# A change to a kernel

A Trainium2 kernel in raw Bass. Each change is traced through the code before it is run; then its result is given, and at the end why.

## The inputs

From the reference program:

~~~python
D_MODEL = 1024
BATCH = 1
SEQ = 256
DEPTH = 2
HEAD_DIM = 64
RWKV_DIM = 3 * D_MODEL // 8
CONV_DIM = D_MODEL // 4
ATTN_DIM = D_MODEL - RWKV_DIM - CONV_DIM
RWKV_HEADS = RWKV_DIM // HEAD_DIM
CONV_GROUPS = CONV_DIM // HEAD_DIM
ATTN_HEADS = ATTN_DIM // HEAD_DIM
DECAY_LORA = 32
ICLR_LORA = 32
VRES_LORA = 16
GATE_LORA = 64
RWKV_IN = 3 * RWKV_DIM + DECAY_LORA + ICLR_LORA + GATE_LORA
CONV_IN = 3 * CONV_DIM
ATTN_IN = 3 * ATTN_DIM
N_IN = RWKV_IN + CONV_IN + ATTN_IN
CONV_WIDTH = 3
DILATED_PATTERNS = ((128, 1), (512, 4), (2048, 16))
ATTN_BLOCK = 128
DIL_SPAN = ATTN_BLOCK * 16
ROPE_THETA = 10000.0
D_FF = 3584
N_EXPERTS = 8
TOP_K = 2
MOE_BLOCK = 128
N_DENSE = (DEPTH + 1) // 2
N_MOE = DEPTH // 2
NORM_EPS = 1e-6
GN_EPS = 64e-5
kernel_name = 'hybrid_rwkv7_shortconv_dilatedattn_moe'
~~~

The reference program's inputs, by name, type and shape:

~~~text
x: float32 [1, 256, 1024]
mix_norm: float32 [2, 1024]
w_in: float32 [2, 1024, 3200]
tshift_mu: float32 [2, 1280]
vres_w_in: float32 [1, 1024, 16]
vres_mu: float32 [1, 16]
vres_v0: float32 [1, 384]
vres_v2: float32 [1, 16, 384]
decay_w0: float32 [2, 384]
decay_w2: float32 [2, 32, 384]
iclr_a0: float32 [2, 384]
iclr_a2: float32 [2, 32, 384]
gate_g2: float32 [2, 64, 384]
k_k: float32 [2, 384]
k_a: float32 [2, 384]
r_k: float32 [2, 6, 64]
ln_x_w: float32 [2, 384]
ln_x_b: float32 [2, 384]
conv_w: float32 [2, 3, 256]
conv_out_norm: float32 [2, 4, 64]
q_norm: float32 [2, 64]
k_norm: float32 [2, 64]
attn_out_norm: float32 [2, 6, 64]
w_o: float32 [2, 1024, 1024]
ffn_norm: float32 [2, 1024]
dense_wg: float32 [1, 1024, 3584]
dense_wu: float32 [1, 1024, 3584]
dense_wd: float32 [1, 3584, 1024]
router: float32 [1, 1024, 8]
moe_wg: float32 [1, 8, 1024, 3584]
moe_wu: float32 [1, 8, 1024, 3584]
moe_wd: float32 [1, 8, 3584, 1024]
~~~

## The kernel

This version passes the check below. Parts that the changes do not touch are left out, as marked.

~~~python
from collections import namedtuple
from contextlib import ExitStack
import numpy as np
import concourse.bass as bass
from concourse import mybir
F32 = mybir.dt.float32
F32R = mybir.dt.float32r
I32 = mybir.dt.int32
U32 = mybir.dt.uint32
U8 = mybir.dt.uint8
ALU = mybir.AluOpType
ACT = mybir.ActivationFunctionType
AX = mybir.AxisListType
P = 128
D = 1024
T = 256
L = 2
KT = D // P
RW = 384
NRT = RW // P
HEADS = 6
HD = 64
# ... lines 23 to 25 left out
NE = 8
C = 64
NC = T // C
CW = 512
NJ = F // CW
# ... lines 31 to 34 left out
PIECE = HALF // 2
PIECES = 4
TAIL = N_IN // CW
TAIL_COLS = N_IN + VRES - TAIL * CW
NORM_EPS = 1e-6
GN_EPS = 64e-5
DECAY = float(np.exp(-0.5))
SEL_ROWS = 12
SEL_STEP = 32
SEL_GROUPS = (3, 2)
# ... lines 45 to 51 left out
N_CONST = _at
# ... lines 53 to 59 left out
N_PARAM = _at
SEATS = tuple({"A": P, "B": C}[kind] for kind in "BABABAAB")
FULL = SEATS.count(P)
# ... lines 63 to 75 left out
        at, n = CONST_COLS[name]
# ... lines 77 to 90 left out
    seen = np.zeros((T, T))
# ... lines 92 to 97 left out
    place, at = np.zeros(NE), {P: 0, C: FULL}
# ... lines 99 to 120 left out
def decoder_trunk(nc, x, consts, masks, params, lora, vres_v2, w_in, w_tail, w_o, dense_wg, dense_wu, dense_wd,
                  router, gains, moe_wg, moe_wu, moe_wd, out):
    with ExitStack() as ctx:
        def sem(name):
# ... lines 125 to 130 stand in the diff
        spare = ctx.enter_context(nc.sbuf_tensor("spare", [P, EXTRA], F32))
        flag = ctx.enter_context(nc.sbuf_tensor("flag", [P, 1], I32))
        order_id = ctx.enter_context(nc.sbuf_tensor("order_id", [P, NE], I32))
        to_row = [ctx.enter_context(nc.sbuf_tensor(f"to_row{n}", [P, 1], U32)) for n in range(2)]
        w_hi = ctx.enter_context(nc.sbuf_tensor("w_hi", [P, PIECES, PIECE], F32R))
        w_lo = ctx.enter_context(nc.sbuf_tensor("w_lo", [P, PIECES, PIECE], F32R))
        acts_hi = ctx.enter_context(nc.sbuf_tensor("acts_hi", [P, KT * T], F32R))
        acts_lo = ctx.enter_context(nc.sbuf_tensor("acts_lo", [P, KT * T], F32R))
        with nc.sbuf_tensor("da", [P, 8 * T], F32R) as da:
            da_hi, da_lo = da[:, 0:4 * T], da[:, 4 * T:8 * T]
        late = ctx.enter_context(nc.sbuf_tensor("late", [P, HALF], F32))
        psum = ctx.enter_context(nc.psum_tensor("bank", [P, 8, 512], F32))
        bank = [psum[:, b, :] for b in range(8)]
        h_hi, h_lo = (a[:, :].rearrange("p (k t) -> p k t", k=KT) for a in (acts_hi, acts_lo))
# ... lines 145 to 149 left out
            def take(self, n):
                a = self.at
                self.at += n
                assert self.at <= self.size, (self.at, self.size)
                return self.ap[:, a:a + n]
        keep = Region(arena[:, :], ARENA)
# ... lines 156 to 160 left out
        xT = keep.take(KT * T).rearrange("p (k t) -> p k t", k=KT)
        hT = keep.take(KT * T).rearrange("p (k t) -> p k t", k=KT)
        small = keep.take(320)
        rms, eps, gn_eps = small[:, 300:302], small[:, 302:303], small[:, 303:304]
# ... lines 165 to 168 left out
        pT = keep.take(22 * T).rearrange("p (k t) -> p k t", k=22)
        v_att = keep.take(2 * RW).rearrange("p (b n) -> p b n", b=2)
        v_first = keep.take(NRT * T).rearrange("p (i t) -> p i t", i=NRT)
# ... lines 172 to 177 stand in the diff
        inv_w, a_gate, tmp1, tmp2 = [g.rearrange("p (i t) -> p i t", i=NRT) for g in gram]
        g_gate = keep.take(NRT * T).rearrange("p (i t) -> p i t", i=NRT)
# ... lines 180 to 184 left out
        head_rn = keep.take(T)
# ... lines 186 to 243 left out
        pv_tok = small[:, 208:208 + 2 * VRES].rearrange("p (b n) -> p b n", b=2)
# ... lines 245 to 250 stand in the diff
            if j == NJ - 1:
                return acts_hi[:, 0:4 * T], acts_lo[:, 0:4 * T]
            return da_hi, da_lo
        def const(name, rows=P):
            at, n = CONST_COLS[name]
            return cst[0:rows, at:at + n]
        def param(l, name, i=0):
            at = l * N_PARAM + PARAM_COLS[name][0] + i
            return prm[:, at:at + 1]
        def spread(ap, n):
            return ap.rearrange("p (a m) -> p a m", a=1).to_broadcast([ap.shape[0], n, ap.shape[1]])
# ... lines 262 to 295 left out
        x_in = sem("x_in")
# ... lines 297 to 299 left out
        params_in = sem("params_in")
# ... lines 301 to 304 left out
        pc_free = sem("pc_free")
        x_turned = sem("x_turned")
        x_kept = sem("x_kept")
        x_left = sem("x_left")
        warm_set = sem("warm_set")
        sq_ready = sem("sq_ready")
# ... lines 311 to 317 stand in the diff
        conv_ready = sem("conv_ready")
# ... lines 319 to 325 left out
        rn_ready = sem("rn_ready")
        h_ready = sem("h_ready")
        unit_done = sem("unit_done")
        pv_kept = sem("pv_kept")
        unit_kept = sem("unit_kept")
# ... lines 331 to 396 left out
        wo_done = sem("wo_done")
# ... lines 398 to 403 stand in the diff
        da_low = sem("da_low")
        x_ffn = sem("x_ffn")
# ... lines 406 to 435 left out
        dn_done = sem("dn_done")
# ... lines 437 to 440 left out
        CHUNKS = (4, 5, 6, 2, 0, 1, 3)
# ... lines 442 to 455 left out
        SPLIT_IN = (4, 5, 2, 0, 1)
# ... lines 457 to 465 left out
        DENSE0 = 4 * len(SPLIT_IN) + KT
# ... lines 467 to 481 left out
        ORDER = [("g", 0), ("u", 0)]
# ... lines 483 to 501 left out
        slot_of, count_of, before = [], [], []
# ... lines 503 to 514 left out
        PER_E = len(EXPERT)
# ... lines 516 to 518 left out
        PIECES_E = 2 * PER_E
# ... lines 520 to 526 left out
        place_of = {key: i for i, key in enumerate(ORDER)}
# ... lines 528 to 546 left out
        def half_cols(slot):
# ... lines 548 to 554 stand in the diff
        TURN_BANKS = (2, 3, 4, 5)
# ... lines 556 to 638 left out
        def _(pool):
            pool_steps = [0]
            def then(ins):
                pool_steps[0] += 1
                ins.then_inc(pool_step, 1)
                pool.wait_ge(pool_step, pool_steps[0])
# ... lines 645 to 667 left out
            for l in range(L):
# ... lines 669 to 676 left out
                for n, mask in ((1, "strict"), (3, "incl")):
                    pool.tensor_tensor(by_six(gram[n]), by_six(gram[n]), spread(const(mask), 2 * HEADS),
                                       ALU.mult).then_inc(raw_masked, 1)
# ... lines 680 to 685 stand in the diff
                pool.indirect_dma_start(out, bass.IndirectOffsetOnAxis(index[:, :], 0), rows, None,
                                        compute_op=ALU.add).then_inc(rows_out, 16)
                pool.wait_ge(rows_out, 16 * (done + 1))
# ... lines 689 to 707 left out
        def _(pe):
# ... lines 709 to 724 left out
            def three(out_, a_hi, a_lo, b_hi, b_lo, first, final, **kw):
                pe.matmul(out_, a_hi, b_hi, start=first, stop=False, **kw)
                pe.matmul(out_, a_hi, b_lo, start=False, stop=False, **kw)
                return pe.matmul(out_, a_lo, b_hi, start=False, stop=final, **kw)
            def high_first(out_, weight_hi, weight_lo, hi, lo, low, first):
                if low:
                    pe.matmul(out_, weight_hi, lo, start=False, stop=False, skip_group_check=True)
                else:
                    pe.matmul(out_, weight_hi, hi, start=first, stop=False, skip_group_check=True)
                    pe.matmul(out_, weight_lo, hi, start=False, stop=False, skip_group_check=True)
# ... lines 735 to 747 stand in the diff
                pe.wait_ge(ms_ready, n + 1)
                for b in range(2):
                    last = mm(bank[SUM_BANKS[n]][:, T + b * P:T + (b + 1) * P], rms[:, b:b + 1].to_broadcast([P, P]), ident)
                last.then_inc(rn_ready, 1)
# ... lines 752 to 768 left out
            def head_spread(n, n_tiles, banks):
                pe.wait_ge(hs_root, n + 1)
                for t in by_group(n, n_tiles):
                    g = group_of(n, t)
                    at = (t // 2 if n % 2 else t % 2) * T
                    rows = slice(SEL_STEP * g, SEL_STEP * g + SEL_ROWS)
                    ins = mm(bank[banks[g]][:, at:at + T], selout[rows, t, :], head_rn[rows, :])
                    if last_of_group(n, t, n_tiles):
                        ins.then_inc(hs_bc, 1)
            def project(l, place, kind, n, first, final, u):
# ... lines 779 to 793 left out
                for k in range(KT):
# ... lines 795 to 800 stand in the diff
                                     k == 0, k == KT - 1)
                    elif kind == "cm":
                        c0 = n % 4 * P
                        last = mm(b[:, 0:T], w[:, c0:c0 + P], hT[:, k, :], k == 0, k == KT - 1)
                    else:
                        wide = P + VRES if l else P
# ... lines 807 to 812 stand in the diff
                        seen = max(bank_place(l, us0 + i)[2] for i in range(len(mine)))
                        if seen:
                            pe.wait_ge(unit_kept, UNIT0[l] + seen)
# ... lines 816 to 832 stand in the diff
                            o = bank[b][:, at:at + T]
# ... lines 834 to 844 stand in the diff
# ... lines 845 to 1121 left out
            def turn_output(l):
                pe.wait_ge(on_ready, l + 1)
                pe.wait_ge(o_ready, HEADS * l + HEADS)
                for i in range(NRT):
                    for b in range(2):
                        at = i % 2 * T + b * P
                        last = pe.transpose(bank[(4, 3)[i // 2]][:, at:at + P],
# ... lines 1129 to 1138 stand in the diff
                    pe.wait_ge(inputs_in, 16 * N_INPUTS)
                    lora_products(l, (("w", (4, 5)), ("a", (6, 7))))
                def lora_g():
                    pe.wait_ge(lora_kept, LORA0[l] + 1)
                    lora_products(l, (("g", (4, 5)),))
                def lora_v():
                    if l:
# ... lines 1146 to 1152 stand in the diff
                    if ch in TOGETHER:
# ... lines 1154 to 1176 left out
                for j in range(4):
# ... lines 1178 to 1182 left out
                    else:
# ... lines 1184 to 1208 stand in the diff
                                        if low:
                                            pe.wait_ge(h_low, KT + 1)
# ... lines 1211 to 1226 stand in the diff
                            last_ = three_w(bank[4 + dt // 2][:, dt % 2 * T:dt % 2 * T + T],
                                            w_hi[:, q, ws], w_lo[:, q, ws],
# ... lines 1229 to 1232 left out
                    def down(j, pieces=range(4)):
                        pe.wait_ge(da_low, j + 1)
                        for q in pieces:
                            pe.wait_ge(lo_ready, DENSE0 + 4 * place_of[("d", j)] + q + 1)
                            down_piece(j, q, range(KT)).then_inc(pc_free, 1)
                    def last_down():
                        down(NJ - 1, range(0, 2))
                        pe.wait_ge(lo_ready, DENSE0 + PIECES_E)
# ... lines 1241 to 1257 stand in the diff
                        if kind == "d" and j == NJ - 1:
# ... lines 1259 to 1455 left out
        def _(act):
            steps = [0]
            def then(ins):
                steps[0] += 1
                ins.then_inc(act_step, 1)
                act.wait_ge(act_step, steps[0])
            def copy(o, i, **kw):
# ... lines 1463 to 1469 stand in the diff
                    n = halves[("in", l, ch, q // 2)]
                    if q % 2 == 0:
                        act.wait_ge(ring_in[slot_of[n]], count_of[n])
                    act.wait_ge(pc_free, IN0[l, ch] + q + 1)
                    copy(w_hi[:, q, :], ring[:, slot_of[n], q % 2 * PIECE:(q % 2 + 1) * PIECE]).then_inc(hi_ready, 1)
            def split_out(l, i):
# ... lines 1476 to 1478 left out
                act.wait_ge(pc_free, WO0[l] + i + 1)
                copy(w_hi[:, i % 4, :], ring[:, slot_of[n], k % 2 * PIECE:(k % 2 + 1) * PIECE]).then_inc(hi_ready, 1)
            def keep_rows(hf):
                act.wait_ge(pe_turned, hf + 1)
                for b in range(2):
                    act.activation(hT[:, 4 * hf + 2 * b:4 * hf + 2 * b + 2, :].rearrange("p k t -> p (k t)"), bank[ROWS_BANKS[hf][b]][:, :], ACT.Square,
# ... lines 1485 to 1526 stand in the diff
                act.activation(head_rn[rows, :], head_rn[rows, :], ACT.Sqrt).then_inc(hs_root, 1)
            def keep_unit(l, kind, n):
# ... lines 1529 to 1535 left out
                else:
                    if l:
                        copy(pv_tok[:, n, :], b[:, P:P + VRES]).then_inc(pv_kept, 1)
                    ins = copy(v_att[:, n, 2 * P:3 * P], b[:, 0:P])
                ins.then_inc(unit_kept, 1)
            def keep_pair(l, ch, kind, n):
# ... lines 1542 to 1548 stand in the diff
                    src = bank[banks[i // 2]][:, i % 2 * T:i % 2 * T + T]
# ... lines 1550 to 1658 left out
            def dense_split(kind, j, pieces=range(4)):
                for q in pieces:
                    n = halves[(kind, 0, j, q // 2)]
                    if q % 2 == 0:
                        act.wait_ge(ring_in[slot_of[n]], count_of[n])
                    act.wait_ge(pc_free, DENSE0 + 4 * place_of[(kind, j)] + q + 1)
                    copy(w_hi[:, q, :], ring[:, slot_of[n], q % 2 * PIECE:(q % 2 + 1) * PIECE]).then_inc(
                        hi_ready, 1)
            def split(kind, j, seen, pieces=range(4)):
                for q in pieces:
# ... lines 1669 to 1672 left out
                    act.wait_ge(pc_free, seen.pieces + (MOE0 + c + 1))
                    raw = slot_tile(seen.slots[h])[:, c % 2 * PIECE:(c % 2 + 1) * PIECE]
                    copy(w_hi[:, q, :], raw).then_inc(hi_ready, 1)
# ... lines 1676 to 1692 stand in the diff
                act.activation(sq_qk, pT[:, 16:22, :], ACT.Square).then_inc(qk_sq, 1)
# ... lines 1694 to 1730 left out
                if l:
                    act.dma_start(gain_rows, gains).then_inc(gain_in, 16)
                    for hf in range(2):
                        keep_rows(hf)
# ... lines 1735 to 1760 stand in the diff
                        dense_high(j - 1)
                        dense_split("u", j)
# ... lines 1763 to 1877 left out
        def _(dve):
            steps = [0]
            def then(ins):
                steps[0] += 1
                ins.then_inc(dve_step, 1)
                dve.wait_ge(dve_step, steps[0])
# ... lines 1884 to 1886 left out
            def split_in(l, ch, pieces=range(4)):
                for q in pieces:
                    n = halves[("in", l, ch, q // 2)]
                    dve.wait_ge(hi_ready, IN0[l, ch] + q + 1)
                    TT(w_lo[:, q, :], ring[:, slot_of[n], q % 2 * PIECE:(q % 2 + 1) * PIECE],
                       w_hi[:, q, :].bitcast(F32), ALU.subtract).then_inc(lo_ready, 1)
            def split_out(l, i):
# ... lines 1894 to 1896 left out
                TT(w_lo[:, i % 4, :], ring[:, slot_of[n], k % 2 * PIECE:(k % 2 + 1) * PIECE],
                   w_hi[:, i % 4, :].bitcast(F32), ALU.subtract).then_inc(lo_ready, 1)
# ... lines 1899 to 1941 stand in the diff
                then(TS(t_[0:rows, :, 0:1], p_[0:rows, :, 0:1], -1.0, None, ALU.mult))
                then(TT(t_[0:rows, :, 1:T], p_[0:rows, :, 0:T - 1], p_[0:rows, :, 1:T], ALU.subtract))
                for i in range(n):
                    o = p_[0:rows, i, :] if o_ is None else o_
                    ins = STT(o, t_[0:rows, i, :], mu(i)[0:rows, :], p_[0:rows, i, :], ALU.mult, ALU.add)
                return ins
# ... lines 1948 to 1954 stand in the diff
                    return dve.copy_predicated(by_six(ap), spread(mask, 6), by_six(bank[b][:, 0:QUAD]))
# ... lines 1956 to 2107 left out
            def dense_split(kind, j, pieces=range(4)):
                for q in pieces:
                    n = halves[(kind, 0, j, q // 2)]
                    dve.wait_ge(hi_ready, DENSE0 + 4 * place_of[(kind, j)] + q + 1)
                    TT(w_lo[:, q, :], ring[:, slot_of[n], q % 2 * PIECE:(q % 2 + 1) * PIECE],
                       w_hi[:, q, :].bitcast(F32), ALU.subtract).then_inc(lo_ready, 1)
            def split(kind, j, seen, pieces=range(4)):
                for q in pieces:
                    c = 4 * place_of[(kind, j)] + q
                    dve.wait_ge(hi_ready, seen.pieces + (MOE0 + c + 1))
                    raw = slot_tile(seen.slots[c // 2])[:, c % 2 * PIECE:(c % 2 + 1) * PIECE]
# ... lines 2119 to 2142 stand in the diff
                for i in range(6):
                    last = STT(pT[:, 16 + i, :], pT[:, 16 + i, :], param(l, "q_g" if i < 3 else "k_g"),
# ... lines 2145 to 2147 left out
                dve.wait_ge(unit_kept, kept(l, "cm", 9))
# ... lines 2149 to 2218 left out
                for j in range(4):
                    if j < 3:
                        dve.wait_ge(wo_done, 3 * l + j + 1)
                    else:
                        dve.wait_ge(pc_free, PIECES + WO0[l] + KT)
                    two = xT[:, 2 * j:2 * j + 2, :]
                    TT(two, two, bank[WO_BANKS[j]][:, :].rearrange("p (k t) -> p k t", k=2), ALU.add).then_inc(
# ... lines 2226 to 2236 stand in the diff
                        for i in range(2):
                            cs = slice(i * 512, (i + 1) * 512)
                            last = TT(dense_act[:, cs], dense_sil[:, cs], bank[2 + i][:, :], ALU.mult)
                        last.then_inc(da_ready, 1)
                    def dense_low(j):
# ... lines 2242 to 2248 stand in the diff
                        if j > 1:
# ... lines 2250 to 2265 stand in the diff
                return ap.rearrange("p (b e) -> p b e", b=2)
            sel, logits, first, second, cand, gates = (cols(16 * n) for n in range(6))
# ... lines 2268 to 2523 left out
~~~

## The check

Each version is built for the chip and then run in the instruction-level simulator with its race detector on. The run must end, and the outputs must be finite and agree with the reference within bounds. A version can fail by a data race, a semaphore race, a deadlock, NaN or inf, wrong values, a read of memory that it has not written, or a refusal by the build. The simulator fills memory that was never written with NaN and refuses most reads of bytes that still belong to an earlier tile.

## Change 1, to the kernel above

~~~diff
--- before.py
+++ after.py
@@ -125,6 +125,10 @@
             return ctx.enter_context(nc.semaphore(name))
         ring = ctx.enter_context(nc.sbuf_tensor("ring", [P, SLOTS, HALF], F32))
         ARENA = 26220
+        RAW_AT = N_CONST + L * N_PARAM + L * RW + RW + KT * NE + 2 * KT * T + 320 + 22 * T + 2 * RW + NRT * T + NRT * NC * (C + 1)
+        with nc.sbuf_tensor("raw_pad", [P, RAW_AT], F32), nc.sbuf_tensor("raw_hi", [P, KT, T], F32R) as raw_hi, \
+                nc.sbuf_tensor("raw_lo", [P, KT, T], F32R) as raw_lo:
+            u_hi, u_lo = raw_hi[:, :, :], raw_lo[:, :, :]
         arena = ctx.enter_context(nc.sbuf_tensor("arena", [P, ARENA], F32))
         mask8 = ctx.enter_context(nc.sbuf_tensor("mask8", [P, 12 * C], U8))
         EXTRA = 3072
@@ -172,6 +176,7 @@
         w65 = keep.take(NRT * NC * (C + 1)).rearrange("p (i c t) -> p i c t", i=NRT, c=NC)
         QUAD = 2 * NRT * C
         ALL = 2 * QUAD
+        assert keep.at == RAW_AT
         grams = keep.take(4 * ALL)
         gram = [grams[:, n * ALL:(n + 1) * ALL] for n in (0, 2, 1, 3)]
         k_grams = grams[:, 2 * ALL:4 * ALL].rearrange("p (s e u x) -> p e u s x", s=2, e=2, u=2)
@@ -245,6 +250,8 @@
         dense = Region(arena[:, phase:ARENA], ARENA - phase)
         dense_sil = dense.take(4 * T)
         dense_act = dense.take(4 * T)
+        dense_z = dense.take(4 * T)
+        dense_rn = dense.take(T)
         assert dense.at <= 22 * T + 2 * RW
         mask_in = sq_qk.rearrange("p k t -> p (k t)")[:, 0:12 * C]
         def da_parts(j):
@@ -311,7 +318,6 @@
         ss_ready = sem("ss_ready")
         ms_ready = sem("ms_ready")
         rt_ready = sem("rt_ready")
-        eps_set = sem("eps_set")
         conv_squared = sem("conv_squared")
         conv_kept = sem("conv_kept")
         conv_root = sem("conv_root")
@@ -398,6 +404,10 @@
         wo_added = sem("wo_added")
         h_high = sem("h_high")
         h_low = sem("h_low")
+        u_high = sem("u_high")
+        u_low = sem("u_low")
+        z_done = sem("z_done")
+        sil_scaled = sem("sil_scaled")
         ds_done = sem("ds_done")
         da_ready = sem("da_ready")
         da_high = sem("da_high")
@@ -548,7 +558,9 @@
             return slot_tile(slot).rearrange("p (k c) -> p k c", k=KT // 2)
         def half_rows(slot):
             return slot_tile(slot).rearrange("p (i c) -> p i c", i=2)
-        SUM_BANKS = (7, 5, 3, 5)
+        SUM_BANKS = (7, 5, 7, 5)
+        RAW_CHUNKS = (4, 5)
+        DENSE_PLACE = (0, 6, 7, 3, 4, 5, 1, 2)
         WO_BANKS = (0, 1, 6, 7)
         TURN_AT = 2
         ROWS_BANKS = ((2, 3), (4, 0))
@@ -680,6 +692,11 @@
                 convolution(l)
                 pool.wait_ge(tt_done, 10 * l + 10)
                 pool.memset(y_cross[0:C, 0:RW], 0.0).then_inc(yc_zero, 1)
+                if l == 0:
+                    for j in range(NJ):
+                        pool.wait_ge(ds_done, j + 1)
+                        sil = dense_sil.rearrange("p (q t) -> p q t", q=4)
+                        pool.tensor_tensor(sil, sil, spread(dense_rn, 4), ALU.mult).then_inc(sil_scaled, 1)
             def add_rows(index, rows, seen, done):
                 pool.wait_ge(gate_ready, seen.pairs + 1)
                 pool.wait_ge(yg_kept, seen.outs + 2)
@@ -735,13 +752,11 @@
             def keep_awake(b, products):
                 for _ in range(products):
                     mm(bank[b][:, 0:T], ident, cst[:, 0:T])
-            def sum_squares(n, k, frees=0):
+            def sum_squares(n, k):
                 pe.wait_ge(sq_ready, KT * (n - 1) + k + 1)
                 for b in range(2):
                     last = pe.matmul(bank[SUM_BANKS[n]][:, b:b + 1], hT[:, k, b * P:(b + 1) * P], ones[:, 0:1],
                                      start=k == b == 0, stop=k == KT - 1, skip_group_check=True)
-                    if frees and b == 0:
-                        last.then_inc(pc_free, frees)
                 if k == KT - 1:
                     last.then_inc(ss_ready, 1)
             def spread_rms(n):
@@ -795,6 +810,8 @@
                     w = half_cols(slot_of[ns[k // 4]])[:, k % 4, :]
                     if first and ch in SPLIT_IN and k % 2 == 0:
                         pe.wait_ge(lo_ready, IN0[l, ch] + k // 2 + 1)
+                    if kind == "vb" and k == n == 0:
+                        pe.wait_ge(h_ready, KT * (l + 1))
                     if ch in SPLIT_IN:
                         ws = slice(k % 2 * CW + n % 4 * P, k % 2 * CW + (n % 4 + 1) * P)
                         last = three(b[:, 0:T], w_hi[:, k // 2, ws], w_lo[:, k // 2, ws], h_hi[:, k, :], h_lo[:, k, :],
@@ -807,6 +824,7 @@
                         last = mm(b[:, 0:wide], hT[:, k, n * P:(n + 1) * P], w[:, 0:wide], k == 0, k == KT - 1)
                 last.then_inc(unit_done, 1)
             def project_together(l, ch, mine, us0, hooks):
+                hi, lo = (u_hi, u_lo) if ch in RAW_CHUNKS else (h_hi, h_lo)
                 for q in range(PIECES):
                     pe.wait_ge(lo_ready, IN0[l, ch] + q + 1)
                     if q == 0:
@@ -816,17 +834,19 @@
                     for i in range(2):
                         k = 2 * q + i
                         if ch == CHUNKS[0] and k == 0:
-                            pe.wait_ge(h_high, KT * 2 * l + 1)
+                            pe.wait_ge(u_high, KT * l + 1)
                             for low in range(2):
                                 if low:
-                                    pe.wait_ge(h_low, KT * 2 * l + 1)
+                                    pe.wait_ge(u_low, KT * l + 1)
                                 for m, (kind, n) in enumerate(mine):
                                     b, at, _ = bank_place(l, us0 + m)
                                     high_first(bank[b][:, at:at + T], w_hi[:, q, n % 4 * P:(n % 4 + 1) * P],
-                                               w_lo[:, q, n % 4 * P:(n % 4 + 1) * P], h_hi[:, k, :], h_lo[:, k, :],
+                                               w_lo[:, q, n % 4 * P:(n % 4 + 1) * P], hi[:, k, :], lo[:, k, :],
                                                low, m % 2 == 0)
                             continue
                         if ch == CHUNKS[0]:
+                            pe.wait_ge(u_low, KT * l + k + 1)
+                        if ch == 2:
                             pe.wait_ge(h_low, KT * 2 * l + k + 1)
                         for m, (kind, n) in enumerate(mine):
                             b, at, _ = bank_place(l, us0 + m)
@@ -834,11 +854,11 @@
                             first, final = k == 0 and m % 2 == 0, k == KT - 1
                             if kind == "cm":
                                 ws = slice(i * CW + n % 4 * P, i * CW + (n % 4 + 1) * P)
-                                last = three(o, w_hi[:, q, ws], w_lo[:, q, ws], h_hi[:, k, :], h_lo[:, k, :],
+                                last = three(o, w_hi[:, q, ws], w_lo[:, q, ws], hi[:, k, :], lo[:, k, :],
                                              first, final, skip_group_check=True)
                             else:
                                 ws, hs = slice(i * CW + 2 * P, i * CW + 4 * P), slice(n * P, (n + 1) * P)
-                                last = three(o, h_hi[:, k, hs], h_lo[:, k, hs], w_hi[:, q, ws], w_lo[:, q, ws],
+                                last = three(o, hi[:, k, hs], lo[:, k, hs], w_hi[:, q, ws], w_lo[:, q, ws],
                                              first, final, skip_group_check=True)
                     last.then_inc(pc_free, 1)
                     if q in hooks:
@@ -1129,10 +1149,14 @@
                                             o_tok[:, b, 2 * i:2 * i + 2, :].rearrange("p h d -> p (h d)"), ident)
                 last.then_inc(ot_done, 1)
             for l in range(L):
-                if l == 0:
-                    spread_rms(0)
-                    keep_awake(6, 4)
                 us = units(l)
+                def sums_of_first():
+                    if l:
+                        pe.wait_ge(x_ffn, 4)
+                        for k in range(KT):
+                            sum_squares(2, k)
+                def spread_first():
+                    spread_rms(2 * l)
                 def lora_wa():
                     pe.wait_ge(hs_used, 2 * l + 1)
                     pe.wait_ge(lora_act, l + 1)
@@ -1146,7 +1170,8 @@
                         pe.wait_ge(lora_kept, LORA0[l] + 2)
                         pe.wait_ge(vres_shifted, l)
                         lora_products(l, (("v", (6, 7)),))
-                HOOKS = {2: {1: lambda: head_spread(2 * l, 6, (5, 6, 7))}, 0: {1: lora_wa, 2: lora_g, 3: lora_v}}
+                HOOKS = {4: {1: sums_of_first, 2: spread_first},
+                         2: {1: lambda: head_spread(2 * l, 6, (5, 6, 7))}, 0: {1: lora_wa, 2: lora_g, 3: lora_v}}
                 for u, unit in enumerate(us):
                     ch = CHUNKS[unit[0]]
                     at = unit[1:3]
@@ -1184,25 +1209,24 @@
                         last.then_inc(pc_free, 2)
                     if j and l:
                         turn_rows(j - 1)
-                    elif j:
-                        sum_squares(1, 2 * j - 2)
-                        sum_squares(1, 2 * j - 1)
+                    elif j >= 2:
+                        sum_squares(1, 2 * j - 4)
+                        sum_squares(1, 2 * j - 3)
                 if l:
                     turn_rows(3)
                     keep_awake(7, 5)
                 else:
-                    sum_squares(1, KT - 2)
-                    sum_squares(1, KT - 1)
-                    keep_awake(2, 1)
-                    spread_rms(1)
-                    keep_awake(2, 3)
+                    pe.wait_ge(wo_added, 2)
                     def columns(kind, j):
                         if j:
-                            pe.wait_ge(ds_done if kind == "g" else da_ready, j)
+                            pe.wait_ge(z_done if kind == "g" else da_ready, j)
+                        if kind == "u" and j == 0:
+                            pe.wait_ge(wo_added, 4)
                         for q in range(4):
                             pe.wait_ge(lo_ready, DENSE0 + 4 * place_of[(kind, j)] + q + 1)
                             for i in range(2):
                                 k = 2 * q + i
+                                at = DENSE_PLACE[k]
                                 if kind == "g" and j == k == 0:
                                     pe.wait_ge(h_high, KT + 1)
                                     for low in range(2):
@@ -1211,16 +1235,21 @@
                                         for t in range(4):
                                             ws = slice(t * P, (t + 1) * P)
                                             high_first(bank[t // 2][:, t % 2 * T:t % 2 * T + T], w_hi[:, q, ws],
-                                                       w_lo[:, q, ws], h_hi[:, k, :], h_lo[:, k, :], low, t % 2 == 0)
+                                                       w_lo[:, q, ws], h_hi[:, at, :], h_lo[:, at, :], low, t % 2 == 0)
                                     continue
                                 if kind == "g" and j == 0:
                                     pe.wait_ge(h_low, KT + k + 1)
                                 for t in range(4):
                                     ws = slice(i * CW + t * P, i * CW + (t + 1) * P)
                                     last_ = three_w(bank[(0 if kind == "g" else 2) + t // 2][:, t % 2 * T:t % 2 * T + T],
-                                                    w_hi[:, q, ws], w_lo[:, q, ws], h_hi[:, k, :], h_lo[:, k, :],
+                                                    w_hi[:, q, ws], w_lo[:, q, ws], h_hi[:, at, :], h_lo[:, at, :],
                                                     k == 0 and t % 2 == 0, k == KT - 1)
                             last_.then_inc(pc_free, 1)
+                            if kind == "g" and j == 0 and q == 1:
+                                for k in range(4, KT):
+                                    sum_squares(1, k)
+                            if kind == "g" and j == 0 and q == 2:
+                                spread_rms(1)
                     def down_piece(j, q, dts):
                         for dt in dts:
                             ws = slice(dt * P, (dt + 1) * P)
@@ -1241,17 +1270,9 @@
                         for r in range(4):
                             for q in range(2, 4):
                                 last_ = down_piece(NJ - 1, q, (2 * r, 2 * r + 1))
-                            last_.then_inc(dn_done, 1)
-                            if r >= 2:
-                                sum_squares(2, 2 * r - 4)
-                                sum_squares(2, 2 * r - 3)
-                        sum_squares(2, 4, 2)
-                        sum_squares(2, 5)
-                        sum_squares(2, 6)
-                        sum_squares(2, 7)
-                        keep_awake(1, 1)
-                        spread_rms(2)
-                        keep_awake(1, 2)
+                            if r < 3:
+                                last_.then_inc(dn_done, 1)
+                        last_.then_inc(pc_free, 2)
                     def three_w(*a):
                         return three(*a, skip_group_check=True)
                     for kind, j in ORDER:
@@ -1463,7 +1484,7 @@
                 return act.activation(o, i, ACT.Copy, **kw)
             def high_h(n, ks=range(KT)):
                 for k in ks:
-                    act.wait_ge(h_ready, KT * n + k + 1)
+                    act.wait_ge(h_ready, KT * (n // 2) + k + 1)
                     copy(h_hi[:, k, :], hT[:, k, :]).then_inc(h_high, 1)
             def split_in(l, ch, pieces=range(4)):
                 for q in pieces:
@@ -1485,42 +1506,38 @@
                                    accum_out=row_sums[:, 2 * hf + b:2 * hf + b + 1]).then_inc(row_squared, 1)
                 for b in range(2):
                     copy(x_tok[:, b, 512 * hf:512 * (hf + 1)], bank[ROWS_BANKS[hf][b]][:, :]).then_inc(act_turned, 1)
-            def norm(n, ready, between=None):
-                done, base, tiles = ready
-                if n == 2:
-                    between(range(0, 2))
-                if n == 1:
-                    between(range(0, 1))
-                for i in range(KT // tiles):
-                    act.wait_ge(done, base + i + 1)
-                    ks = slice(tiles * i, tiles * (i + 1))
-                    act.activation(hT[:, ks, :], xT[:, ks, :], ACT.Square).then_inc(sq_ready, tiles)
-                    if n == 1 and i == 0:
-                        between(range(1, 2))
+            def scaled_high(k, hi, at, gain, done):
+                act.activation(hi[:, at, :], xT[:, k, :], ACT.Identity, scale=gain).then_inc(done, 1)
+            def squares(i):
+                ks = slice(2 * i, 2 * i + 2)
+                act.activation(hT[:, ks, :], xT[:, ks, :], ACT.Square).then_inc(sq_ready, 2)
+            def root_of_sums(n):
                 act.wait_ge(ss_ready, n + 1)
                 act.activation(rms, bank[SUM_BANKS[n]][:, 0:2], ACT.Sqrt, bias=eps, scale=1.0 / D).then_inc(rt_ready, 1)
-                between(range(2, 3))
             def first_norm():
-                act.wait_ge(eps_set, 1)
+                act.wait_ge(warm_set, 2)
                 act.activation(root_of, eps, ACT.Sqrt)
                 scratch = hT.rearrange("p (b k) t -> p b (k t)", b=2)
-                act.wait_ge(x_in, 16)
+                def high_of_turned(i):
+                    act.wait_ge(x_turned, i + 1)
+                    for k in (2 * i, 2 * i + 1):
+                        act.activation(u_hi[:, k, :], bank[TURN_BANKS[i]][:, k % 2 * T:(k % 2 + 1) * T], ACT.Identity,
+                                       scale=param(0, "mix_norm", k)).then_inc(u_high, 1)
+                act.wait_ge(params_in, 16)
+                for i in range(2):
+                    high_of_turned(i)
+                split_in(0, 4, range(0, 1))
+                for i in range(2, 4):
+                    high_of_turned(i)
+                split_in(0, 4, range(1, 4))
                 for b in range(2):
                     last = act.activation(scratch[:, b, :], x_tok[:, b, :], ACT.Square, accum_out=x_sums[:, b:b + 1])
                 last.then_inc(ss_ready, 1)
                 act.wait_ge(ss_ready, 1)
                 act.activation(rms, x_sums, ACT.Sqrt, bias=eps, scale=1.0 / D).then_inc(rt_ready, 1)
-                split_in(0, 4, range(0, 1))
                 for i in range(2, 4):
-                    act.wait_ge(x_turned, i + 1)
                     copy(xT[:, 2 * i:2 * i + 2, :].rearrange("p k t -> p (k t)"),
                          bank[TURN_BANKS[i]][:, :]).then_inc(x_left, 1)
-                high_h(0, range(0, 2))
-                split_in(0, 4, range(1, 2))
-                high_h(0, range(2, 4))
-                split_in(0, 4, range(2, 3))
-                high_h(0, range(4, 8))
-                split_in(0, 4, range(3, 4))
             def root(n):
                 act.wait_ge(hs_rec, n + 1)
                 rows = slice(0, SEL_STEP * SEL_GROUPS[n % 2])
@@ -1542,7 +1559,13 @@
                 act.wait_ge(pc_free, PIECES + IN0[l, ch] + PIECES)
                 b = bank[bank_place(l, [v[1:3] for v in units(l)].index((kind, n)))[0]][:, :]
                 b = b.rearrange("p (n t) -> p n t", n=2)
-                copy(pT[:, n:n + 2, :] if kind == "cm" else v_att[:, 0:2, 0:2 * P], b).then_inc(unit_kept, 2)
+                if kind == "cm":
+                    copy(pT[:, n:n + 2, :], b).then_inc(unit_kept, 2)
+                else:
+                    act.wait_ge(ms_ready, 2 * l + 1)
+                    for t in range(2):
+                        last = act.activation(v_att[:, t, 0:2 * P], b[:, t, :], ACT.Identity, scale=rms[:, t:t + 1])
+                    last.then_inc(unit_kept, 2)
             def keep_lora(l, n, o, banks, func, bias):
                 act.wait_ge(lora_done, LORA0[l] + (2, 2, 3, 4)[n])
                 for i in range(NRT):
@@ -1676,17 +1699,26 @@
             for l in range(L):
                 if l:
                     act.activation(root_of, eps, ACT.Sqrt)
-                    norm(2, (x_ffn, 0, 2), lambda pieces: split_in(1, 4, pieces))
-                    high_h(2, range(0, 3))
-                    split_in(1, 4, range(3, 4))
-                    high_h(2, range(3, KT))
+                    split_in(1, 4, range(0, 2))
+                    for i in range(4):
+                        act.wait_ge(x_ffn, i + 1)
+                        for k in (2 * i, 2 * i + 1):
+                            scaled_high(k, u_hi, k, param(1, "mix_norm", k), u_high)
+                        squares(i)
+                    split_in(1, 4, range(2, 4))
+                    split_in(1, 5, range(0, 2))
+                    root_of_sums(2)
+                    split_in(1, 5, range(2, 3))
                 else:
                     first_norm()
-                split_in(l, 5, range(0, 3))
+                    split_in(0, 5, range(0, 3))
                 keep_pair(l, 4, "cm", 16)
                 keep_pair(l, 4, "cm", 18)
                 split_in(l, 5, range(3, 4))
-                split_in(l, 2, range(0, 3))
+                high_h(2 * l, range(0, 4))
+                split_in(l, 2, range(0, 1))
+                high_h(2 * l, range(4, KT))
+                split_in(l, 2, range(1, 3))
                 keep_pair(l, 5, "cm", 20)
                 act.wait_ge(unit_kept, kept(l, "cm", 21))
                 act.wait_ge(mask_set, 1)
@@ -1735,26 +1767,29 @@
                     act.wait_ge(ss_ready, 4)
                     act.activation(rms, rms, ACT.Sqrt, bias=eps, scale=1.0 / D).then_inc(rt_ready, 1)
                 else:
-                    norm(1, (wo_added, 0, 2), lambda pieces: dense_split("g", 0, pieces))
-                if l == 0:
-                    high_h(1, range(0, 3))
-                    dense_split("g", 0, range(3, 4))
-                    high_h(1, range(3, KT))
-                if l == 0:
+                    dense_split("g", 0, range(0, 1))
+                    for i in range(4):
+                        act.wait_ge(wo_added, i + 1)
+                        for k in (2 * i, 2 * i + 1):
+                            scaled_high(k, h_hi, DENSE_PLACE[k], param(0, "ffn_norm", k), h_high)
+                        squares(i)
+                        if i == 0:
+                            dense_split("g", 0, range(1, 2))
+                    dense_split("g", 0, range(2, 4))
+                    dense_split("u", 0, range(0, 2))
+                    root_of_sums(1)
                     def dense_silu(j):
-                        act.wait_ge(pc_free, PIECES + DENSE0 + 4 * (place_of[("g", j)] + 1))
+                        act.wait_ge(z_done, j + 1)
                         if j:
                             act.wait_ge(da_ready, j)
-                        for i in range(2):
-                            last = act.activation(dense_sil[:, i * 512:(i + 1) * 512], bank[i][:, :], ACT.Silu)
-                        last.then_inc(ds_done, 1)
+                        act.activation(dense_sil, dense_z, ACT.Silu).then_inc(ds_done, 1)
                     def dense_high(j):
                         act.wait_ge(da_ready, j + 1)
                         if j:
                             last_user = ("d", j - 1) if j < NJ - 1 else ("u", j)
                             act.wait_ge(pc_free, PIECES + DENSE0 + 4 * (place_of[last_user] + 1))
                         copy(da_parts(j)[0], dense_act).then_inc(da_high, 1)
-                    dense_split("u", 0)
+                    dense_split("u", 0, range(2, 4))
                     dense_silu(0)
                     for j in range(1, NJ):
                         dense_split("g", j)
@@ -1899,43 +1934,72 @@
             def h_low_part(n, k):
                 dve.wait_ge(h_high, KT * n + k + 1)
                 TT(h_lo[:, k, :], hT[:, k, :], h_hi[:, k, :].bitcast(F32), ALU.subtract).then_inc(h_low, 1)
-            def norm(n, l, gain, between):
-                rn = bank[SUM_BANKS[n]][:, T:2 * T]
+            def scaled_low(k, hi, lo, at, gain, high, seen, done):
+                dve.wait_ge(high, seen + k + 1)
+                STT(lo[:, at, :], xT[:, k, :], gain, hi[:, at, :].bitcast(F32), ALU.mult, ALU.subtract).then_inc(done, 1)
+            def inverse_root(n):
                 dve.wait_ge(rt_ready, n + 1)
                 dve.reciprocal(rms, rms).then_inc(ms_ready, 1)
-                dve.wait_ge(rn_ready, n + 1)
-                for k in range(KT):
-                    STT(hT[:, k, :], xT[:, k, :], param(l, gain, k), rn, ALU.mult, ALU.mult).then_inc(h_ready, 1)
-                    if k:
-                        h_low_part(n, k - 1)
-                    if k in (2, 5):
-                        between(range(k // 3 + 2, k // 3 + 3))
-                h_low_part(n, KT - 1)
-                dve.wait_ge(h_ready, KT * (n + 1))
-            def first_norm():
-                def keep_x(i):
-                    dve.wait_ge(x_turned, i + 1)
+            def normal(l, ks):
+                for k in ks:
+                    STT(hT[:, k, :], xT[:, k, :], param(l, "mix_norm", k), bank[SUM_BANKS[2 * l]][:, T:2 * T], ALU.mult,
+                        ALU.mult).then_inc(h_ready, 1)
+            def head_bias(l):
+                rows = slice(0, SEL_STEP * SEL_GROUPS[0])
+                then(dve.reciprocal(head_rn[rows, :], bank[SUM_BANKS[2 * l]][rows, T:2 * T]))
+                then(STT(head_rn[rows, :], head_rn[rows, :], NORM_EPS, head_rn[rows, :], ALU.mult, ALU.mult))
+            def low_h(l, ks):
+                for k in ks:
+                    h_low_part(2 * l, k)
+            def first_parts():
+                def low_of_turned(i):
+                    for k in (2 * i, 2 * i + 1):
+                        dve.wait_ge(u_high, k + 1)
+                        STT(u_lo[:, k, :], bank[TURN_BANKS[i]][:, k % 2 * T:(k % 2 + 1) * T], param(0, "mix_norm", k),
+                            u_hi[:, k, :].bitcast(F32), ALU.mult, ALU.subtract).then_inc(u_low, 1)
+                for i in range(2):
+                    low_of_turned(i)
+                split_in(0, 4, range(0, 1))
+                for i in range(2, 4):
+                    low_of_turned(i)
+                split_in(0, 4, range(1, 4))
+                for i in range(2):
                     TS(xT[:, 2 * i:2 * i + 2, :].rearrange("p k t -> p (k t)"), bank[TURN_BANKS[i]][:, :], 1.0, None,
                        ALU.mult).then_inc(x_kept, 1)
-                keep_x(0)
-                dve.wait_ge(rt_ready, 1)
-                dve.reciprocal(rms, rms).then_inc(ms_ready, 1)
-                keep_x(1)
-                split_in(0, 4, range(0, 1))
+                inverse_root(0)
+                dve.wait_ge(x_left, 2)
+                dve.wait_ge(x_kept, 2)
+                split_in(0, 5, range(0, 2))
                 dve.wait_ge(rn_ready, 1)
-                dve.wait_ge(x_kept, 2)
-                for k in range(KT):
-                    if k == 4:
-                        dve.wait_ge(x_left, 2)
-                    STT(hT[:, k, :], xT[:, k, :], param(0, "mix_norm", k), bank[SUM_BANKS[0]][:, T:2 * T], ALU.mult,
-                        ALU.mult).then_inc(h_ready, 1)
-                    if k:
-                        h_low_part(0, k - 1)
-                    if k in (2, 6):
-                        split_in(0, 4, range(k // 4 + 1, k // 4 + 2))
-                h_low_part(0, KT - 1)
-                split_in(0, 4, range(3, 4))
-                dve.wait_ge(h_ready, KT)
+                normal(0, range(KT))
+                head_bias(0)
+                split_in(0, 5, range(2, 4))
+                low_h(0, range(0, 4))
+            def second_parts():
+                for i in range(4):
+                    if i < 3:
+                        dve.wait_ge(dn_done, i + 1)
+                    else:
+                        dve.wait_ge(pc_free, PIECES + DENSE0 + 4 * 3 * NJ)
+                    TT(xT[:, 2 * i:2 * i + 2, :], xT[:, 2 * i:2 * i + 2, :],
+                       bank[4 + i][:, :].rearrange("p (k t) -> p k t", k=2), ALU.add).then_inc(x_ffn, 1)
+                    if i == 0:
+                        continue
+                    dve.wait_ge(x_ffn, i)
+                    for k in (2 * i - 2, 2 * i - 1):
+                        scaled_low(k, u_hi, u_lo, k, param(1, "mix_norm", k), u_high, KT, u_low)
+                dve.wait_ge(x_ffn, 4)
+                for k in (KT - 2, KT - 1):
+                    scaled_low(k, u_hi, u_lo, k, param(1, "mix_norm", k), u_high, KT, u_low)
+                split_in(1, 4, range(2, 4))
+                split_in(1, 5, range(0, 2))
+                inverse_root(2)
+                split_in(1, 5, range(2, 3))
+                dve.wait_ge(rn_ready, 3)
+                normal(1, range(KT))
+                head_bias(1)
+                split_in(1, 5, range(3, 4))
+                low_h(1, range(0, 4))
             def shift(l, p_, mu, t_, o_=None, rows=P):
                 n = p_.shape[1]
                 t_ = t_[:, 0:n, :]
@@ -1948,7 +2012,10 @@
             def head_factor(n, b, first, second, ops):
                 dve.wait_ge(hs_sum, sum(SEL_GROUPS) * (n // 2) + SEL_GROUPS[0] + n % 2 * SEL_GROUPS[1])
                 rows = slice(0, SEL_STEP * SEL_GROUPS[n % 2])
-                then(TS(head_rn[rows, :], bank[b][rows, 0:T], first, second, *ops))
+                if n % 2:
+                    then(TS(head_rn[rows, :], bank[b][rows, 0:T], first, second, *ops))
+                else:
+                    then(STT(head_rn[rows, :], bank[b][rows, 0:T], first, head_rn[rows, :], *ops))
                 dve.reciprocal(head_rn[rows, :], head_rn[rows, :]).then_inc(hs_rec, 1)
             def recurrence(l):
                 def copied(ap, mask, b):
@@ -2119,24 +2186,26 @@
                     TT(w_lo[:, q, :], raw, w_hi[:, q, :].bitcast(F32), ALU.subtract).then_inc(lo_ready, 1)
             dve.memset(spare[:, 0:T], 0.0).then_inc(warm_set, 1)
             dve.memset(gn_eps, GN_EPS)
-            dve.memset(eps, NORM_EPS).then_inc(eps_set, 1)
+            dve.memset(eps, NORM_EPS).then_inc(warm_set, 1)
             dve.wait_ge(params_in, 16)
             for l in range(L):
                 if l:
-                    norm(2, l, "mix_norm", lambda pieces: split_in(1, 4, pieces))
+                    second_parts()
                 else:
-                    first_norm()
+                    first_parts()
                 rT, kT, vT = pT[:, 0:3, :], pT[:, 3:6, :], pT[:, 6:9, :]
                 if l:
                     gain0 = N_PARAM * l + PARAM_COLS["ffn_norm"][0]
                     TT(router_w, router_w, stretch(prm[:, gain0:gain0 + KT], NE), ALU.mult).then_inc(router_set, 1)
-                split_in(l, 5)
+                split_in(l, 2, range(0, 1))
+                low_h(l, range(4, KT))
+                dve.wait_ge(h_ready, KT * (l + 1))
                 if l == 0:
                     dve.wait_ge(inputs_in, 16 * N_INPUTS)
                     dve.tensor_copy(mask8[:, :], mask_in).then_inc(mask_set, 1)
                     dve.wait_ge(consts_in, 16)
-                split_in(l, 2, range(0, 3))
-                head_factor(2 * l, 4, 1.0 / HD, NORM_EPS, (ALU.mult, ALU.add))
+                split_in(l, 2, range(1, 3))
+                head_factor(2 * l, 4, 1.0 / HD, None, (ALU.mult, ALU.add))
                 split_in(l, 2, range(3, 4))
                 split_in(l, 0, range(0, 1))
                 dve.wait_ge(hs_bc, sum(SEL_GROUPS) * l + SEL_GROUPS[0])
@@ -2226,11 +2295,31 @@
                         wo_added, 1)
                     if l == 0 and j in (0, 2):
                         dense_split("g", 0, range(j // 2, j // 2 + 1))
+                    if l == 0 and j:
+                        dve.wait_ge(wo_added, j)
+                        for k in (2 * j - 2, 2 * j - 1):
+                            scaled_low(k, h_hi, h_lo, DENSE_PLACE[k], param(0, "ffn_norm", k), h_high, KT, h_low)
                 dve.wait_ge(wo_added, 4 * l + 4)
                 if l == 0:
-                    norm(1, 0, "ffn_norm", lambda pieces: dense_split("g", 0, pieces))
+                    for k in (KT - 2, KT - 1):
+                        scaled_low(k, h_hi, h_lo, DENSE_PLACE[k], param(0, "ffn_norm", k), h_high, KT, h_low)
+                    dense_split("g", 0, range(2, 4))
+                    dense_split("u", 0, range(0, 2))
+                    inverse_root(1)
+                    dense_split("u", 0, range(2, 3))
+                    dve.wait_ge(rn_ready, 2)
+                    then(TS(dense_rn, bank[SUM_BANKS[1]][:, T:2 * T], 1.0, None, ALU.mult))
+                    def dense_scale(j):
+                        dve.wait_ge(pc_free, PIECES + DENSE0 + 4 * (place_of[("g", j)] + 1))
+                        if j:
+                            dve.wait_ge(ds_done, j)
+                        for i in range(2):
+                            cs = slice(i * 512, (i + 1) * 512)
+                            last = TT(dense_z[:, cs].rearrange("p (q t) -> p q t", q=2),
+                                      bank[i][:, :].rearrange("p (q t) -> p q t", q=2), spread(dense_rn, 2), ALU.mult)
+                        last.then_inc(z_done, 1)
                     def dense_multiply(j):
-                        dve.wait_ge(ds_done, j + 1)
+                        dve.wait_ge(sil_scaled, j + 1)
                         dve.wait_ge(pc_free, PIECES + DENSE0 + 4 * (place_of[("u", j)] + 1))
                         if j:
                             dve.wait_ge(da_low, j)
@@ -2242,7 +2331,8 @@
                         dve.wait_ge(da_ready, j + 1)
                         dve.wait_ge(da_high, j + 1)
                         TT(da_parts(j)[1], dense_act, da_parts(j)[0].bitcast(F32), ALU.subtract).then_inc(da_low, 1)
-                    dense_split("u", 0)
+                    dense_split("u", 0, range(3, 4))
+                    dense_scale(0)
                     dense_split("g", 1)
                     dense_multiply(0)
                     for j in range(1, NJ):
@@ -2250,16 +2340,12 @@
                             dense_split("g", j)
                         dense_split("u", j)
                         dense_low(j - 1)
+                        dense_scale(j)
                         dense_split("d", j - 1)
                         dense_multiply(j)
                     dense_low(NJ - 1)
                     dense_split("d", NJ - 1)
                     split_in(1, 4, range(0, 2))
-                    for i in range(4):
-                        dve.wait_ge(dn_done, i + 1)
-                        TT(xT[:, 2 * i:2 * i + 2, :], xT[:, 2 * i:2 * i + 2, :],
-                           bank[4 + i][:, :].rearrange("p (k t) -> p k t", k=2), ALU.add).then_inc(x_ffn, 1)
-                    dve.wait_ge(x_ffn, 4)
             def cols(at, n=16):
                 return small[:, at:at + n]
             def per(ap):
~~~

### Trace

1. Hunks in order:
- Scoped `raw_pad`, `raw_hi`, `raw_lo` give `u_hi`, `u_lo`, at about the arena address where `grams` begins; `assert keep.at == RAW_AT`.
- `dense_z`, `dense_rn` added.
- `eps_set` dropped; `u_high`, `u_low`, `z_done`, `sil_scaled` added.
- `SUM_BANKS` becomes (7, 5, 7, 5); `RAW_CHUNKS` and `DENSE_PLACE` added.
- Pool multiplies `dense_sil` by `dense_rn`.
- PE: chunks 4 and 5 read raw `u`; norm sums move into hooks and FFN columns; `last_down` frees its pieces itself.
- ACT: `first_norm`, `scaled_high`, `squares`, `keep_pair` with `scale=rms`, later `high_h`, `dense_silu` from SBUF.
- DVE: `first_parts`, `second_parts`, `head_bias`, `dense_scale`, low parts.

2. Arena overlay. `QUAD` = 2*3*64 = 384, `ALL` = 768, `grams` = 3072 floats, `g_gate` = 768. The two raw tensors need 2*8*256 = 4096 floats, so at least 256 floats (`u_lo` at k = 7 among them) lie past `g_gate`. The takes at lines 180 to 184 are left out, as is the place of `sq_qk`, which receives the masks early. Nothing printed settles that overlap. `dense` now takes 3*1024 + 256 = 3328 of 6400, so its assertion holds.

3. `warm_set`. DVE raises it twice, and ACT's `act.wait_ge(warm_set, 2)` precedes reading `eps`. Both increments come from the FIFO DVE, with `eps` second. Closed by `memset(eps, NORM_EPS).then_inc(warm_set, 1)`.

4. Counts. `h_ready` now rises 8 per layer; `high_h(2)` waits 8 + k + 1 through `KT * (n // 2)`. `h_high` reaches 8 (layer 0 mix), 16 (`scaled_high` of the FFN), 24 (layer 1), matching `h_low_part`'s `KT * n + k + 1` at n = 2. `u_high` reaches 8 then 16, matching `KT * l + 1` and `seen` = `KT`. `sq_ready` gives 8 for n = 1 and 16 for n = 2. `ms_ready` for v is 1 and 3 by `2 * l + 1`. All agree.

5. Layer 0 order, chunk 4. PE pieces 0 to 2 need DVE splits; the hook after q = 2 waits `ms_ready` 1. DVE reaches `inverse_root(0)` after all chunk 4 splits and two copies, with no need of piece 3. ACT's root takes its sums from `x_tok`, and of PE it waits only for the opening transposes. Its removed `x_in` wait is covered by `x_turned`, since PE transposes the same input first. No cycle. Chunk 5 waits on `lo_ready`, which DVE raises only after `dve.wait_ge(x_left, 2)` and `x_kept` 2, so the turned banks are released for it. Chunk 4's own banks come from `bank_place`, left out.

6. The turned banks themselves. ACT runs, for i = 0, k = 0 then 1:
`act.activation(u_hi[:, k, :], bank[TURN_BANKS[i]][:, k % 2 * T:(k % 2 + 1) * T], ...).then_inc(u_high, 1)`.
DVE runs `dve.wait_ge(u_high, k + 1)` and then
`STT(u_lo[:, k, :], bank[TURN_BANKS[i]][:, ...], ...)`.
Can both engines be in bank 2 together? ACT finishes k = 0, so `u_high` = 1. DVE is released and reads bank 2, columns 0:256. ACT has no wait between k = 0 and k = 1, because `x_turned` is tested once per i, so it goes on to read bank 2, columns 256:512. Nothing orders these two reads.

7. Same pair for the other trips. i = 1: after `u_high` = 3, DVE reads bank 3 at 0:256 while ACT reads 256:512. i = 2 and i = 3 repeat it in banks 4 and 5 after `u_high` 5 and 7. A later ACT split cannot separate them, since the split follows both k of an i.

8. Does read against read matter? The Trainium skill, under PSUM, states that ScalarE and VectorE reads overlapping in one bank and quadrant raise a collision, disjoint columns included, and that the data read is mostly wrong. Both reads span all 128 partitions, so all four quadrants are shared. In the removed code the turned banks were divided: `keep_x(0)` and `keep_x(1)` on DVE took banks 2 and 3, and ACT's copies `for i in range(2, 4)` took banks 4 and 5. The new code loses that separation. The bytes are disjoint and neither access writes, so only a bank-level rule makes this a conflict; the page's rule is bank-level.

9. A second point in bank 7: `normal(0)` and `head_bias(0)` on DVE now run while PE computes chunk 5. That is safe only if chunk 5 and chunk 6 are not placed in bank 7, and `bank_place` is left out. For chunk 6 the wait `KT * (l + 1)` covers `normal` but not the reciprocal in `head_bias`. Undecided.

10. Head mathematics. Raw q and k carry the factor rms. `head_bias` forms NORM_EPS * rms² from the reciprocal of the spread inverse, and `head_factor` computes sum/HD plus that. The scale cancels exactly as required. v is scaled by per-token inverse `rms`. Closed.

11. FFN start. `wo_added` 1 frees ACT to write places 0 and 6 of `h_hi`; 2 gives 7 and 3; 3 gives 4 and 5; 4 gives 1 and 2. Which output tiles wo still reads there is left out. PE sums k = 0,1 at j = 2 and 2,3 at j = 3, available from `squares(0)` and `squares(1)`. ACT's g splits 0 and 1 need six wo pieces complete, before the final two. Sums 4 to 7 follow g piece 1, and the spread follows piece 2; `inverse_root(1)` needs u pieces 0 and 1, whose slots g pieces 0 and 1 have freed. No cycle.

12. Dense loop. z = g*rn, silu, Pool times rn, then times raw u: correct algebra. `dense_rn` is written under `then`, and reaches Pool through `z_done` and `ds_done`. Pool's operands are SBUF. `dense_z` reuse waits `ds_done` j; `dense_sil` reuse waits `da_ready` j. Bank 5 is copied before `down` can pass `da_low` 1. Closed.

13. Layer 1. `last_down` adds two to `pc_free`, reaching `PIECES + DENSE0 + 84`, which DVE's fourth add awaits. `sums_of_first` waits `x_ffn` 4 before using bank 7, so the down result is already read. Splits for chunk 5 pieces 0 to 2 need only chunk 4 pieces 0 to 2. No cycle.

14. Weighing. Counts, algebra and deadlock checks hold. The first thing met that nothing orders is step 6: ACT and DVE in one turned bank, reachable at every i in the first instructions of layer 0. The overlay tail and bank 7 remain unseen, and both would also be races. It is less than certain that the detector counts two reads of disjoint columns. The forecast is a PSUM bank conflict, hence a data race, with a pass remaining quite possible.

Verdict before the run: it fails with a data race (chance of passing: 45 in 100).

### Result

The version failed with a data race.

~~~text
PsumBankConflict: PSUM bank conflict (core 0): DVE READ(bank) and the earlier Activation READ(bank) both use PSUM bank 2, partitions 0-31, and nothing orders them: the earlier instruction is Activation instruction #3 and engine DVE is only synchronized with Activation instructions through #2.
Prior Instruction I-12847 : ACT Activation out=[dt.float32r@raw_hi_set+256:[[2048, 128], [1, 256]]] in=[dt.float32@bank_set+1280:[[4096, 128], [1, 256]], 0, dt.float32@arena_set+2699:[[26220, 128], [1, 1]], 0] func=ActivationFunctionType.Identity  update:S[u_high]++1
Current Instruction I-15653 : DVE TensorScalarPtr wait:S[u_high]>=1 out=[dt.float32r@raw_lo_set:[[2048, 128], [1, 256]]] in=[dt.float32@bank_set+1024:[[4096, 128], [1, 256]], dt.float32@arena_set+2698:[[26220, 128], [1, 1]], dt.float32@raw_hi_set:[[2048, 128], [1, 256]]] op0=AluOpType.mult reverse0=False op1=AluOpType.subtract reverse1=False apply_transpose=False is_tensor_scalar_addr=False is_scalar_tensor_tensor=True is_tensor_tensor_scan=False negate_second_output=False  update:S[u_low]++1
~~~

## Trying a fix

Step 6 found it: ACT's k = 1 read, bank_set+1280, is instruction #3, and DVE's k = 0 read, bank_set+1024, waits only for `u_high` 1. The same slip follows in banks 4 and 5: ACT's `x_left` copies never wait for DVE's low parts. Both orders are supplied.

~~~diff
--- before.py
+++ after.py
@@ -1537,4 +1537,5 @@
                 act.activation(rms, x_sums, ACT.Sqrt, bias=eps, scale=1.0 / D).then_inc(rt_ready, 1)
                 for i in range(2, 4):
+                    act.wait_ge(u_low, 2 * i + 2)
                     copy(xT[:, 2 * i:2 * i + 2, :].rearrange("p k t -> p (k t)"),
                          bank[TURN_BANKS[i]][:, :]).then_inc(x_left, 1)
@@ -1955,5 +1956,5 @@
                 def low_of_turned(i):
                     for k in (2 * i, 2 * i + 1):
-                        dve.wait_ge(u_high, k + 1)
+                        dve.wait_ge(u_high, 2 * i + 2)
                         STT(u_lo[:, k, :], bank[TURN_BANKS[i]][:, k % 2 * T:(k % 2 + 1) * T], param(0, "mix_norm", k),
                             u_hi[:, k, :].bitcast(F32), ALU.mult, ALU.subtract).then_inc(u_low, 1)
~~~

DVE enters a turned bank after both ACT reads, at `u_high` 2, 4, 6 and 8. ACT returns to banks 4 and 5 at `u_low` 6 and 8, which need only `u_high` and the first chunk 4 high split, both issued earlier, so no cycle forms. No count or space changes. The arena tail past `g_gate` and the left-out `bank_place` may still hide a second race, so a pass is only somewhat likely. Chance of passing: 62 in 100.

The patched version passed the check.

The pass confirms that the race is gone in the simulator; it was not run on a chip. The patch cures the fault. It gives up the overlap within each turned bank: DVE's first low part no longer runs beside ACT's second read, nor ACT's copies of banks 4 and 5 beside DVE's low parts. No run tested the `u_low` wait alone, so its need rests on the code. The printed lines show no further place to mend.

## Why change 1 failed

The deciding rule comes from the message and the Trainium skill's PSUM page: accesses by two engines to one bank and quadrant must be ordered, reads and disjoint columns included. Before the change no wait was needed, because each turned bank had a single reader.

A chip would be harmed if the reads overlap, which back-to-back ACT reads make likely: the page measures wrong read data and error 1004.

The trace in hindsight. Steps 6 and 8 decided it and hold. Steps 6 to 8 did not reach ACT's later copies of banks 4 and 5, which the patched version also orders. The result settles step 14's doubt: two reads of disjoint columns do count.

Step 9's question about the reciprocal in `head_bias` could be closed from printed lines. DVE makes chunk 5's pieces 2 and 3 in layer 0, and its piece 3 in layer 1, only after `head_bias`, and PE needs them before chunk 6. Step 9's condition that chunk 6 must stay out of bank 7 was therefore too strict. Step 9's doubt about chunk 5 and step 2's overlay tail rest on left-out lines; the patched version touches neither and passed, so the checker found no fault there.

To carry over. When a change brings a second engine to a PSUM bank and 32-partition quadrant that one engine used alone, check that every pair of accesses there by the two engines is ordered, reads and disjoint columns included. A wait for the matching half does not order the other half when the first engine reads that one later, and later re-reads by the first engine need an order too.
